# A change to a kernel

A Trainium2 kernel in Tile. Each change is traced through the code before it is run; then its result is given, and at the end why.

## The inputs

From the reference program:

~~~python
D_MODEL = 2048
BATCH = 1
SEQ = 256
DEPTH = 1
GRID_W = 64
CTX_LEN = 256
DA_HEADS = 8
DA_DH = 64
DA_DV = 2 * DA_DH
GLA_HEADS = 4
GLA_DK = 128
GLA_DV = 256
GLA_RANK = 16
GLA_TAU = 16.0
GLA_CHUNK = 64
PEER_HEADS = 8
PEER_NKEYS = 128
PEER_NEXP = PEER_NKEYS * PEER_NKEYS
PEER_DQ = 256
PEER_TOPK = 16
PEER_TOK_BLOCK = 128
Q_BLOCK = 128
ROPE_BASE = 10000.0
EPS = 1e-6
DA_QK_W = DA_HEADS * 2 * DA_DH
DA_V_W = DA_HEADS * DA_DV
GLA_QK_W = GLA_HEADS * GLA_DK
GLA_V_W = GLA_HEADS * GLA_DV
IN_WIDTHS = (DA_QK_W, DA_QK_W, DA_V_W, GLA_QK_W, GLA_QK_W, GLA_V_W, GLA_V_W, 2 * GLA_RANK, D_MODEL, D_MODEL)
IN_W = sum(IN_WIDTHS)
kernel_name = 'hybrid_diffattn_gla_peer_dit_block'
_drawn_inputs = setup_inputs
def setup_inputs(seed: int = 0) -> dict:
    key = jax.random.key(seed)
    ks = list(jax.random.split(key, 32))
    nrm = lambda shape, s: jax.random.normal(ks.pop(), shape, jnp.float32) * s
    D = D_MODEL
    return {
        'x': nrm((BATCH, SEQ, D), 1.0),
        'c': nrm((BATCH, D), 1.0),
        'ctx': nrm((BATCH, CTX_LEN, D), 1.0),
        'c_ctx': nrm((D,), 1.0),
        'ada_w': nrm((DEPTH, D, 6 * D), 0.5 * D ** -0.5),
        'ada_b': nrm((DEPTH, 6 * D), 0.01),
        'norm1_g': 1.0 + nrm((DEPTH, D), 0.02),
        'norm2_g': 1.0 + nrm((DEPTH, D), 0.02),
        'w_in': nrm((DEPTH, D, IN_W), D ** -0.5),
        'da_qn_g': 1.0 + nrm((DEPTH, DA_DH), 0.02),
        'da_kn_g': 1.0 + nrm((DEPTH, DA_DH), 0.02),
        'da_lam_q1': nrm((DEPTH, DA_DH), 0.1),
        'da_lam_k1': nrm((DEPTH, DA_DH), 0.1),
        'da_lam_q2': nrm((DEPTH, DA_DH), 0.1),
        'da_lam_k2': nrm((DEPTH, DA_DH), 0.1),
        'da_subln_g': 1.0 + nrm((DEPTH, DA_DV), 0.02),
        'gla_w2_f': nrm((DEPTH, GLA_RANK, GLA_QK_W), GLA_RANK ** -0.5),
        'gla_b_f': nrm((DEPTH, GLA_QK_W), 0.1),
        'gla_w2_b': nrm((DEPTH, GLA_RANK, GLA_QK_W), GLA_RANK ** -0.5),
        'gla_b_b': nrm((DEPTH, GLA_QK_W), 0.1),
        'gla_norm_g': 1.0 + nrm((DEPTH, GLA_DV), 0.02),
        'w_br_a': nrm((DEPTH, DA_V_W, D), DA_V_W ** -0.5),
        'w_br_b': nrm((DEPTH, GLA_V_W, D), GLA_V_W ** -0.5),
        'w_out': nrm((DEPTH, D, D), D ** -0.5),
        'peer_wq': nrm((DEPTH, D, PEER_HEADS * PEER_DQ), D ** -0.5),
        'peer_keys': nrm((DEPTH, PEER_HEADS, 2, PEER_NKEYS, PEER_DQ // 2), (PEER_DQ // 2) ** -0.5),
        'peer_u': nrm((DEPTH, PEER_NEXP, D), D ** -0.5),
        'peer_v': nrm((DEPTH, PEER_NEXP, D), 1.0),
    }
def setup_inputs(seed=0):
    import zlib
    import numpy as np
    out = dict(_drawn_inputs(seed))
    spreads = {}
    factors = {'norm1_g': 4.56,
     'da_qn_g': 8.0,
     'da_kn_g': 8.0,
     'da_lam_q1': 8.0,
     'da_lam_k1': 7.496,
     'da_lam_q2': 200.0,
     'da_lam_k2': 4.628,
     'da_subln_g': 180.339,
     'gla_b_f': 5.594,
     'gla_b_b': 5.371,
     'gla_norm_g': 18.993,
     'norm2_g': 21.846}
    for name, (base, spread) in spreads.items():
        noise = np.random.default_rng([zlib.crc32(name.encode()), seed]).standard_normal(out[name].shape)
        drawn = base * np.exp(spread * noise) if base else spread * noise
        out[name] = __import__('jax').numpy.asarray(drawn.astype(out[name].dtype))
    for name, factor in factors.items():
        out[name] = (out[name] * factor).astype(out[name].dtype)
    return out
~~~

## The kernel

This version passes the check below. Parts that the changes do not touch are left out, as marked.

~~~python
from contextlib import ExitStack
import concourse.bass as bass
import concourse.tile as tile
from concourse import mybir
from concourse._compat import with_exitstack
F32 = mybir.dt.float32
F32R = mybir.dt.float32r
U32 = mybir.dt.uint32
AF = mybir.ActivationFunctionType
OP = mybir.AluOpType
AX = mybir.AxisListType
PSUM = bass.MemoryType.PSUM
DRAM = bass.MemoryType.DRAM
D = 2048
T = 256
KT = 16
EPS = 1e-6
FMAX = 3.0e38
NGA = 8
NADA1, NADA2 = 28, 51
G0, G1 = 14, 46
C_ID, C_IOTA, C_SEL, C_END0 = 0, 128, 256, 258
# ... lines 23 to 26 left out
class Stream:
    def __init__(self, nc, pool, blocks, nraw, nsplit, look, on_pool=(), whole=()):
        self.nc, self.pool, self.blocks, self.on_pool, self.whole = nc, pool, blocks, on_pool, whole
        self.nraw, self.nsplit, self.look = nraw, nsplit, look
        self.raw, self.parts = {}, {}
        self.i = self.d = self.s = 0
        self.pend = []
    def later(self, f):
        self.pend.append(f)
    def flush(self):
        while self.pend:
            self.pend.pop(0)()
    def load_to(self, n):
        while self.d < min(n, len(self.blocks)):
            r = self.pool.tile([128, 1024], F32, name="wraw", bufs=self.nraw)
            self.nc.sync.dma_start(r, self.blocks[self.d])
            self.raw[self.d] = r
            self.d += 1
    def split_to(self, n):
        nc = self.nc
        while self.s < min(n, len(self.blocks)):
            self.load_to(self.s + self.nraw)
            r = self.raw.pop(self.s)
            if self.s in self.whole:
                self.parts[self.s] = (r, None)
                self.s += 1
                continue
            hi = self.pool.tile([128, 1024], F32R, name="whi", bufs=self.nsplit)
            lo = self.pool.tile([128, 1024], F32R, name="wlo", bufs=self.nsplit)
            nc.scalar.activation(hi, r, AF.Copy)
            e = nc.gpsimd if self.s in self.on_pool else nc.vector
            e.tensor_tensor(lo, r, hi.bitcast(F32), OP.subtract)
            self.parts[self.s] = (hi, lo)
            self.s += 1
        self.load_to(self.s + self.nraw)
    def next(self):
        self.split_to(self.i + self.look)
        p = self.parts.pop(self.i)
        self.i += 1
        self.flush()
        return p
class Jobs:
    def __init__(self):
        self.lanes = {}
    def add(self, lane, gen, wait=1):
        self.lanes.setdefault(lane, []).append([wait, gen])
    def tick(self, n=1):
        for lane in list(self.lanes.values()):
            if lane:
                j = lane[0]
                j[0] -= n
                if j[0] <= 0:
                    try:
                        j[0] = next(j[1]) or 1
                    except StopIteration:
                        lane.pop(0)
    def limit(self, lane, n):
        while len(self.lanes.get(lane, ())) > n:
            self.tick()
    def drain(self):
        while any(self.lanes.values()):
            self.tick()
@with_exitstack
def block_kernel(ctx, tc, a, out, dbg=None):
    nc = tc.nc
    ctx.enter_context(tc.manual_schedule())
    V, S, G, PE = nc.vector, nc.scalar, nc.gpsimd, nc.tensor
    cst = ctx.enter_context(tc.tile_pool(name="cst", bufs=1))
    wpool = ctx.enter_context(tc.tile_pool(name="wpool", bufs=1))
    dram = ctx.enter_context(tc.tile_pool(name="dram", bufs=1, space=DRAM))
    wa, br = (lambda i: [a["w_a"][2 * i], a["w_a"][2 * i + 1]]), (lambda i: [a["w_br"][i]])
    blocks, on_pool = [], set()
    for i in range(49 + NGA):
# ... lines 100 to 111 left out
    W = Stream(nc, wpool, blocks, 3, 3, 2, on_pool)
    jobs = Jobs()
    ccols = cst.tile([128, 2, KT], F32)
    nc.sync.dma_start(ccols, a["ccols"])
    K0 = cst.tile([128, C_END0], F32)
    ident = K0[:, C_ID:C_ID + 128]
    eps = cst.tile([128, 1], F32)
    V.memset(eps, EPS)
    one = cst.tile([128, 1], F32)
    V.memset(one, 1.0)
    def rsqrt(pool, v, shape, name, ytag=None, ttag=None):
        y = pool.tile(shape, F32, name=name + "y", tag=ytag or name + "y", bufs=1)
        t = pool.tile(shape, F32, name=name + "t", tag=ttag or name + "t", bufs=1)
        S.activation(t, v, AF.Ln, bias=eps[:, 0:1])
        S.activation(y, t, AF.Exp, scale=-0.5)
        V.scalar_tensor_tensor(t, v, EPS, y, op0=OP.add, op1=OP.mult)
        V.scalar_tensor_tensor(t, t, -0.5, y, op0=OP.mult, op1=OP.mult)
        V.scalar_tensor_tensor(y, t, 1.5, y, op0=OP.add, op1=OP.mult)
        return y
    def explog():
        S.preload_act_table_set("natural_log_exp_and_others")
    def split(hi, lo, x):
        S.activation(hi, x, AF.Copy)
        V.tensor_tensor(lo, x, hi.bitcast(F32), OP.subtract)
    nlam = cst.tile([128, 1], F32)
    mid = ExitStack()
    hpool = mid.enter_context(tc.tile_pool(name="hpool", bufs=1))
    H = hpool.tile([128, 2, KT, 512], F32R)
    scd = dram.tile([16, 128], F32)
    P = hpool.tile([128, P_END], F32)
    gcols = hpool.tile([128, 64], F32)
    gpart = hpool.tile([128, 64, 2], F32)
    pst = ExitStack()
    ps = pst.enter_context(tc.tile_pool(name="ps1", bufs=1, space=PSUM))
    def sp(name):
        return ps.tile([128, 512], F32, name="sp", bufs=5)
    with ExitStack() as st:
        p0 = st.enter_context(tc.tile_pool(name="p0", bufs=1))
        whole = {i for i in range(64) if i % 8 in (2, 5)}
        crow = p0.tile([16, 128], F32, name="crow", tag="sq", bufs=2)
        nc.scalar.dma_start(crow, a["c_row"])
        A = Stream(nc, p0, [a["ada1"][i] for i in range(64)], 5, 4, 3, (), whole)
# ... lines 154 to 156 left out
        gs1 = p0.tile([128, KT, 2], F32)
        ada1 = p0.tile([128, 32, 2], F32)
        o2048 = p0.tile([128, 128], F32)
        G.memset(o2048, 1.0 / 2048)
        xs = p0.tile([128, KT, 512], F32)
        sc = p0.tile([128, 2, KT], F32)
        cm = p0.tile([128, KT, 128], F32R)
        G.memset(cm.bitcast(F32), 0.0)
        cf = p0.tile([128, KT, 4], F32)
# ... lines 166 to 177 left out
        tot = p0.tile([128, 512], F32)
        def cols_job(g):
# ... lines 180 to 183 left out
            yield 1
            c = slice(4 * g, 4 * g + 4)
            V.tensor_tensor(ada1[:, c], acols[:, c],
                            P[:, P_ADAB:P_ADAB + 32][:, c, None].to_broadcast([128, 4, 2]), OP.add)
            if g >= 4:
                k0 = 4 * g - 16
                V.scalar_tensor_tensor(gs1[:, k0:k0 + 4], ada1[:, c], 1.0,
                                       P[:, P_N1 + k0:P_N1 + k0 + 4][:, :, None].to_broadcast([128, 4, 2]),
                                       op0=OP.add, op1=OP.mult)
                jobs.add("h", h_job(k0), 1)
        def h_job(k0):
            while normed[0] < k0 + 4:
                yield 1
            for n in range(6):
                if n < 4:
                    k = k0 + n
                    for s, c0 in ((1, 0), (0, 256)):
                        V.tensor_scalar(xs[:, k, c0:c0 + 256], xs[:, k, c0:c0 + 256], gs1[:, k, s:s + 1],
                                        ada1[:, k, s:s + 1], op0=OP.mult, op1=OP.add)
                if 1 <= n < 5:
                    S.activation(H[:, 0, k0 + n - 1], xs[:, k0 + n - 1], AF.Copy)
                if n >= 2:
                    k = k0 + n - 2
                    V.tensor_tensor(H[:, 1, k], xs[:, k], H[:, 0, k].bitcast(F32), OP.subtract)
                yield 1
        def norm_job():
            for k in range(0, KT, 4):
                nc.sync.dma_start(xs[:, k:k + 4, 0:256], a["ctx_t"][:, k:k + 4])
                nc.sync.dma_start(xs[:, k:k + 4, 256:512], a["x_t"][:, k:k + 4])
                yield 1
            yield 2
            for k in range(KT):
                if k == 0:
                    S.activation(tot, xs[:, 0], AF.Square)
                else:
                    sq = p0.tile([128, 512], F32, name="sq", bufs=2)
# ... lines 220 to 225 left out
            yield 2
            for k in range(0, KT, 2):
                G.tensor_tensor(xs[:, k:k + 2], xs[:, k:k + 2],
                                rstd[:, None, :].to_broadcast([128, 2, 512]), OP.mult)
                normed[0] = k + 2
                yield 1
        def lam_job():
            lamv = p0.tile([128, 4, 64], F32, name="lamv", tag="sq", bufs=2)
            nc.sync.dma_start(lamv, a["lam"][None].to_broadcast([128, 4, 64]))
            yield 4
            lsum = p0.tile([128, 2], F32)
            for i in range(2):
                V.scalar_tensor_tensor(lamv[:, 2 * i], lamv[:, 2 * i], 1.0, lamv[:, 2 * i + 1],
                                       op0=OP.mult, op1=OP.mult, accum_out=lsum[:, i:i + 1])
            S.activation(lsum, lsum, AF.Exp)
            V.tensor_tensor(nlam, lsum[:, 1:2], lsum[:, 0:1], OP.subtract)
            V.tensor_scalar(nlam, nlam, -0.2, None, op0=OP.add)
            yield
        jobs.add("norm", norm_job(), 1)
        jobs.add("norm", lam_job(), 1)
        for g in (0, 4, 1, 5, 2, 6, 3, 7):
            acc = ps.tile([128, 512], F32, name="acc", bufs=3)
            for q in range(8):
                hi, lo = A.next()
                for j in range(2):
                    k = q * 2 + j
                    c = slice(j * 512, (j + 1) * 512)
                    if lo is None:
                        PE.matmul(acc[0:4], cf[:, k], hi[:, c], start=False, stop=(k == KT - 1))
                    else:
                        PE.matmul(acc, cm[:, k], hi[:, c], start=(k == 0), stop=False)
                        PE.matmul(acc, cm[:, k], lo[:, c], start=False, stop=(k == KT - 1))
                jobs.tick()
            rows[g] = p0.tile([4, 512], F32, name="rows", bufs=1)
# ... lines 260 to 270 left out
    ypool = yst.enter_context(tc.tile_pool(name="ypool", bufs=1))
    o256 = ypool.tile([128, 128], F32)
    V.memset(o256, 1.0 / 256)
    YA = ypool.tile([128, 2, 8, 256], F32R)
    glr = ypool.tile([32, 512], F32)
    in2 = ExitStack()
    handoff = yst.enter_context(tc.tile_pool(name="handoff", bufs=1))
    ade = []
    def ada2_job(apool, i0, i1, wait):
        for q in range(2):
            cb = apool.tile([128, 1024], F32, name="cb")
            nc.sync.dma_start(cb, scd.rearrange("a b -> (a b)")[None, q * 1024:(q + 1) * 1024].to_broadcast([128, 1024]))
            for i in range(i0, i1):
                r = apool.tile([128, 1024], F32, name="a2", bufs=3)
# ... lines 285 to 289 left out
            while ade:
                ada2_sum(*ade.pop(0))
                yield 1
        c = slice(i0, i1)
        V.tensor_tensor(gcols[:, c], gpart[:, c, 0], gpart[:, c, 1], OP.add)
        V.tensor_tensor(gcols[:, c], gcols[:, c], P[:, P_ADAB + 32:P_ADAB + 96][:, c], OP.add)
    def ada2_sum(cb, i, q, r):
        V.scalar_tensor_tensor(r, r, 1.0, cb, op0=OP.mult, op1=OP.mult, accum_out=gpart[:, i, q:q + 1])
    def product(c0, n, out_, rhs=None, nk=KT):
        acc = ps.tile([128, 512], F32, name="acc", bufs=3)
        for k in range(nk):
            if k % 8 == 0:
                hi, lo = W.next()
            h = hi[:, (k % 8) * 128:(k % 8) * 128 + 128]
            l = lo[:, (k % 8) * 128:(k % 8) * 128 + 128]
            src = H if rhs is None else rhs
            mh, ml = src[:, 0, k, c0:c0 + n], src[:, 1, k, c0:c0 + n]
            PE.matmul(acc[:, :n], h, mh, start=(k == 0), stop=False)
            PE.matmul(acc[:, :n], h, ml, start=False, stop=False)
            PE.matmul(acc[:, :n], l, mh, start=False, stop=(k == nk - 1))
            if (k + 1) % (1024 // n) == 0:
                jobs.tick()
        W.later(lambda: out_(acc))
    def da_values(pool, vt, vh, vl):
        p = sp("vt")
        for b in range(4):
            PE.transpose(p[:, b * 128:(b + 1) * 128], vt[:, b * 128:(b + 1) * 128], ident)
        yield 1
        S.activation(vh, p, AF.Copy)
        yield 1
        V.tensor_tensor(vl, p, vh.bitcast(F32), OP.subtract)
        yield
    def newton(t, v, y):
        V.scalar_tensor_tensor(t, v, EPS, y, op0=OP.add, op1=OP.mult)
        V.scalar_tensor_tensor(t, t, -0.5, y, op0=OP.mult, op1=OP.mult)
        V.scalar_tensor_tensor(y, t, 1.5, y, op0=OP.add, op1=OP.mult)
    def da_head(pool, j, tq, sq, sk, vh, vl):
# ... lines 327 to 333 left out
        rk = pool.tile([128, 512], F32, name="rk", tag="sk", bufs=2)
        tk_ = pool.tile([128, 512], F32, name="rkt", tag="sw", bufs=1)
        rq = pool.tile([128, 4], F32, name="rq", bufs=2)
        tq_ = pool.tile([128, 4], F32, name="rqt", bufs=2)
# ... lines 338 to 346 left out
        sw = pool.tile([128, 2, 256], F32, name="sw", bufs=1)
# ... lines 348 to 354 left out
        mx = pool.tile([128, 4], F32, name="mx", bufs=2)
        z = pool.tile([128, 4], F32, name="z", bufs=2)
        r = pool.tile([128, 4], F32, name="r", bufs=2)
        ah = pool.tile([128, 4, 256], F32R, name="ah", bufs=1)
        al = pool.tile([128, 4, 256], F32R, name="al", bufs=1)
        sc, pt = {}, {}
        def scores(b):
            for m in range(2):
                s = sc[b, m] = sp("s")
                PE.matmul(s, tq[m * 64:m * 64 + 64, 512 + b * 128:640 + b * 128],
                          tq[m * 64:m * 64 + 64, 0:512], start=True, stop=True)
        def maxima(b):
            for m in range(2):
                V.reduce_max(mx[:, 2 * b + m:2 * b + m + 1], sc[b, m], axis=AX.X)
            c = slice(2 * b, 2 * b + 2)
            V.scalar_tensor_tensor(mx[:, c], mx[:, c], -1.0, rq[:, c], op0=OP.mult, op1=OP.mult)
        def exps(b):
            pt[b] = pool.tile([128, 2, 512], F32, name="pt", bufs=2)
            for m in range(2):
                i = 2 * b + m
                S.activation(pt[b][:, m], sc[b, m], AF.Exp, bias=mx[:, i:i + 1], scale=rq[:, i:i + 1],
                             accum_out=z[:, i:i + 1])
        def combine(b):
            c, p = 2 * b, pt[b]
            V.reciprocal(r[:, c:c + 2], z[:, c:c + 2])
            V.tensor_tensor(r[:, c + 1:c + 2], r[:, c + 1:c + 2], nlam, OP.mult)
            V.tensor_scalar(p[:, 0], p[:, 0], r[:, c:c + 1], None, op0=OP.mult)
            V.scalar_tensor_tensor(p[:, 0], p[:, 1], r[:, c + 1:c + 2], p[:, 0], op0=OP.mult, op1=OP.add)
        def turn(b):
            p = sp("at")
            for k in range(4):
                PE.transpose(p[:, k * 128:(k + 1) * 128], pt[b][:, 0, k * 128:(k + 1) * 128], ident)
            return p.rearrange("p (k q) -> p k q", k=4)
# ... lines 388 to 399 left out
        exps(1)
        c0, c1 = slice(0, 128), slice(128, 256)
        S.activation(ah[:, :, c0], p0, AF.Copy)
        yield 1
# ... lines 404 to 413 left out
    def da_out(pool, j, ah, al, vh, vl):
        o = sp("o")[:, 0:256]
        for k in range(4):
            c = slice(k * 128, (k + 1) * 128)
            PE.matmul(o, vh[:, c], ah[:, k], start=(k == 0), stop=False)
            PE.matmul(o, vh[:, c], al[:, k], start=False, stop=False)
            PE.matmul(o, vl[:, c], ah[:, k], start=False, stop=(k == 3))
        yield 1
        so = pool.tile([128, 256], F32, name="so", bufs=1)
        S.activation(so, o, AF.Square)
        og = pool.tile([128, 256], F32, name="og", bufs=1)
# ... lines 425 to 427 left out
        PE.matmul(pm, o128, so, start=True, stop=True)
        yield 1
        y = pool.tile([128, 256], F32, name="oy", bufs=1)
        t = pool.tile([128, 256], F32, name="ot", bufs=1)
        v = pool.tile([128, 256], F32, name="ov", tag="so", bufs=1)
# ... lines 433 to 446 left out
    def da_units(pool, j):
        t = {}
        def v_out(acc):
            vt = ev.tile([128, 512], F32, name="vt", bufs=2)
            S.activation(vt, acc, AF.Copy)
            jobs.limit("db", 0)
            t["vh"] = pool.tile([128, 512], F32R, name="vh", bufs=2)
            t["vl"] = pool.tile([128, 512], F32R, name="vl", bufs=2)
            jobs.add("dv", da_values(pool, vt, t["vh"], t["vl"]), 1)
        def k_out(acc):
            jobs.limit("da", 1)
            t["tq"] = pool.tile([128, 768], F32, name="tq", bufs=2)
            t["sk"] = pool.tile([128, 512], F32, name="sk", bufs=2)
            S.activation(t["sk"], acc, AF.Square)
            S.activation(t["tq"][:, 0:512], acc, AF.Copy, scale=P[:, P_KG:P_KG + 1])
        def q_out(acc):
            t["sq"] = pool.tile([128, 256], F32, name="sq", bufs=2)
            S.activation(t["sq"], acc[:, 0:256], AF.Square)
            S.activation(t["tq"][:, 512:768], acc[:, 0:256], AF.Copy, scale=P[:, P_QG:P_QG + 1])
            jobs.add("da", da_head(pool, j, t["tq"], t["sq"], t["sk"], t["vh"], t["vl"]), 1)
        product(0, 512, v_out)
        product(0, 512, k_out)
        product(256, 256, q_out)
    def gla_head(pool, h, kt, qt, vts, gr):
        def big(name, tag):
            return pool.tile([128, 512], F32, name=name, tag=tag, bufs=2)
        vn = pool.tile([128, 4, 256], F32, name="vn", bufs=1)
        bcol = [P[:, c + h:c + h + 1] for c in (P_BF, P_BB)]
        z, e, la, bt, pv = {}, {}, {}, {}, {}
        def values(u):
            pv[u] = sp("vn")
            for b in range(4):
                PE.transpose(pv[u][:, b * 128:(b + 1) * 128], vts[u][:, b * 128:(b + 1) * 128], ident)
        def values_copy(u):
            S.activation(vn[:, :, u * 128:(u + 1) * 128], pv[u].rearrange("p (b v) -> p b v", b=4), AF.Copy)
        def gate_in(d):
            z[d] = sp("z")
            PE.matmul(z[d], w2[:, d, h * 128:(h + 1) * 128], glr, start=True, stop=True)
        def gate_exp(d):
            e[d] = big("e", "X")
            S.activation(e[d], z[d], AF.Abs, bias=bcol[d])
            S.activation(e[d], e[d], AF.Exp, scale=-1.0)
        def gate_min(d):
            la[d] = big("la", "Y")
            V.tensor_scalar(la[d], z[d], bcol[d], 0.0, op0=OP.add, op1=OP.min)
        def gate_ln(d):
            S.activation(e[d], e[d], AF.Ln, bias=one[:, 0:1])
        def gate_sum(d):
            V.tensor_tensor(la[d], la[d], e[d], OP.subtract)
            bt[d] = pool.tile([128, 512], F32, name="bt", bufs=2)
            r = slice(None, None, 1 if d == 0 else -1)
            V.tensor_tensor_scan(bt[d][:, r], KG[:, C_SMF:C_SMF + 512], la[d][:, r], 0.0, op0=OP.mult, op1=OP.add)
        qi, ki, ks, dec = {}, {}, {}, {}
        def decays(d):
            b3 = bt[d].rearrange("p (c t) -> p c t", c=8)
            last = b3[:, :, 63:64] if d == 0 else b3[:, :, 0:1]
            qi[d] = pool.tile([128, 256], F32, name="q_in", bufs=2)
            ki[d] = pool.tile([128, 256], F32, name="k_in", bufs=2)
            dec[d] = pool.tile([128, 8], F32, name="de", bufs=2)
            ks[d] = big("k_st", "X")
            S.activation(qi[d], bt[d][:, 256:512], AF.Exp, scale=1.0 / 16)
            S.activation(ki[d], bt[d][:, 256:512], AF.Exp, scale=-1.0 / 16)
            S.activation(dec[d][:, :, None], last, AF.Exp, scale=1.0 / 16)
            V.tensor_tensor(ks[d].rearrange("p (c t) -> p c t", c=8), last.to_broadcast([128, 8, 64]), b3,
                            OP.subtract)
        def state_exp(d):
            S.activation(ks[d], ks[d], AF.Exp, scale=1.0 / 16)
            V.tensor_tensor(qi[d], qi[d], qt, OP.mult)
            V.tensor_tensor(ki[d], ki[d], kt[:, 256:512], OP.mult)
        def state_in(d):
            V.tensor_tensor(ks[d], ks[d], kt, OP.mult)
        am = pool.tile([128, 2, 2, 128], F32, name="am", bufs=1)
        att = {}
        def inner(d):
            if d == 0:
                att[0] = sp("att").rearrange("p (d b i) -> p d b i", d=2, b=2)
            for b in range(2):
                c = slice(b * 128, (b + 1) * 128)
                PE.matmul(att[0][:, d, b], ki[d][:, c], qi[d][:, c], start=True, stop=True)
        def inner_mask():
            for d in range(2):
                m = KG[:, (C_MF, C_MB)[d]:(C_MF, C_MB)[d] + 128].bitcast(U32)
                V.copy_predicated(am[:, d], m[:, None, :].to_broadcast([128, 2, 128]), att[0][:, d])
            V.tensor_tensor(am[:, 0], am[:, 0], am[:, 1], OP.add)
        kn, pk = {}, {}
        def turn(d):
            pk[d] = sp("kn")
            for b in range(4):
                c = slice(b * 128, (b + 1) * 128)
                PE.transpose(pk[d][:, c], ks[d][:, c], ident)
        def turn_copy(d):
            kn[d] = big("kn", "Y")
            S.activation(kn[d], pk[d], AF.Copy)
        order = {0: list(range(8)), 1: [3, 2, 1, 0, 7, 6, 5, 4]}
        states, cur, pst_ = {0: {}, 1: {}}, {}, {}
        def state_mm(d, i0):
            p = pst_[d, i0] = [sp("st") for _ in range(2)]
            for i in range(i0, min(i0 + 4, 7)):
                b, r = divmod(order[d][i], 2)
                PE.matmul(p[r][:, b % 2 * 256:b % 2 * 256 + 256], kn[d][r * 64:r * 64 + 64, b * 128:(b + 1) * 128],
                          vn[r * 64:r * 64 + 64, b], start=True, stop=True)
        def state_up(d, i0, n):
            for i in range(i0, i0 + n):
# ... lines 550 to 555 left out
                new = pool.tile([128, 256], F32, name="S", bufs=10)
# ... lines 557 to 622 left out
        for u in range(2):
            for b in range(2):
                PE.matmul(o[:, u * 256 + b * 128:u * 256 + b * 128 + 128], vn[:, 2 + b, u * 128:(u + 1) * 128],
                          am[:, 0, b], start=first, stop=False, skip_group_check=True)
                first = False
            for d in range(2):
                for c in range(4):
                    PE.matmul(o[:, u * 256 + c * 64:u * 256 + c * 64 + 64],
                              states[d][4 + c][:, u * 128:(u + 1) * 128], qi[d][:, c * 64:c * 64 + 64],
                              start=False, stop=(d == 1 and c == 3), skip_group_check=True)
        yield 1
        so = big("gso", "X")
# ... lines 635 to 644 left out
        y = pool.tile([128, 256], F32, name="gry", tag="k_in", bufs=2)
        t = pool.tile([128, 256], F32, name="grt", tag="k_in", bufs=2)
        S.activation(t, pm, AF.Ln, bias=eps[:, 0:1])
        S.activation(y, t, AF.Exp, scale=-0.5)
        yield 1
        newton(t, pm, y)
        V.tensor_tensor(og, og, y[:, None, :].to_broadcast([128, 2, 256]), OP.mult)
        yield 1
        yh, yl = (YB[:, i, 2 * h:2 * h + 2] for i in range(2))
        S.activation(yh, og, AF.Copy)
        yield 1
        V.tensor_tensor(yl, og, yh.bitcast(F32), OP.subtract)
        yield
    def gla_units(h, start):
        t = {"v": []}
        def k_out(acc):
            t["k"] = ev.tile([128, 512], F32, name="kt", bufs=2)
            S.activation(t["k"], acc, AF.Copy)
        def v_out(acc):
            vt = ev.tile([128, 512], F32, name="vt", bufs=2)
            S.activation(vt, acc, AF.Copy)
            t["v"].append(vt)
        def q_out(acc):
            t["q"] = ev.tile([128, 256], F32, name="qt", bufs=2)
            S.activation(t["q"], acc[:, 0:256], AF.Copy, scale=128.0 ** -0.5)
            t["r"] = ev.tile([128, 2, 256], F32, name="gr", bufs=2)
        def r_out(u, acc):
            S.activation(t["r"][:, u], acc[:, 0:256], AF.Copy)
            if u:
                S.activation(t["r"], t["r"], AF.Silu)
                explog()
                start(h, t["k"], t["q"], t["v"], t["r"])
        product(0, 512, k_out)
        product(0, 512, v_out)
        product(0, 512, v_out)
        product(256, 256, q_out)
        product(256, 256, lambda acc: r_out(0, acc))
        product(256, 256, lambda acc: r_out(1, acc))
    explog()
    with tc.tile_pool(name="dapool", bufs=1) as pool:
        K = pool.tile([128, C_END], F32)
        nc.sync.dma_start(K, a["consts"])
        o128 = pool.tile([128, 128], F32)
        V.memset(o128, 1.0 / 128)
        sub8 = pool.tile([128, 1], F32)
        V.tensor_scalar(sub8, P[:, P_SUB:P_SUB + 1], 0.8, None, op0=OP.mult)
        jobs.add("ada", ada2_job(pool, 0, NADA1, (3,)), 1)
        product(0, 512, lambda acc: S.activation(glr, acc[0:32], AF.Copy))
        for j in range(8):
            da_units(pool, j)
        held = []
        gla_units(0, lambda *t: held.append(t))
        W.flush()
        jobs.drain()
    ypool2 = yst.enter_context(tc.tile_pool(name="ypool2", bufs=1))
    YB = ypool2.tile([128, 2, 8, 256], F32R)
    gpool = in2.enter_context(tc.tile_pool(name="gpool", bufs=1))
    KG = gpool.tile([128, C_END2], F32)
    nc.sync.dma_start(KG, a["consts2"])
    w2 = gpool.tile([32, 2, 512], F32)
    V.memset(w2, 0.0)
    nc.sync.dma_start(w2[0:16, 0, :], a["w2f"])
    nc.sync.dma_start(w2[16:32, 1, :], a["w2b"])
    def gla_start(*t):
        jobs.limit("gla", 0)
        jobs.add("gla", gla_head(gpool, *t))
    ag = ExitStack()
    apool = ag.enter_context(tc.tile_pool(name="apool", bufs=1, side="right"))
    jobs.add("ada", ada2_job(apool, NADA1, NADA2, (2,)), 1)
    gla_start(*held[0])
    for h in range(1, 4):
        gla_units(h, gla_start)
    jobs.limit("ada", 0)
    ag.close()
    gapool = yst.enter_context(tc.tile_pool(name="gapool", bufs=1, side="right"))
    GA = {}
    def gate(m):
        def out_(acc):
            GA[m] = gapool.tile([128, 256], F32, name="ga", bufs=NGA + 2)
            S.activation(GA[m], acc[:, 0:256], AF.Copy)
        product(256, 256, out_)
    for m in range(NGA):
        gate(m)
    jobs.drain()
    if dbg:
        dbg("YA", YA.bitcast(F32).rearrange("p a k t -> p (a k t)"))
        dbg("YB", YB.bitcast(F32).rearrange("p a k t -> p (a k t)"))
        dbg("gcols", gcols[:, 0:NADA2])
        if dbg.upto == 1:
            in2.close()
            pst.close()
            yst.close()
            mid.close()
            return
    in2.close()
    ap2 = ExitStack()
    jobs.add("ada", ada2_job(ap2.enter_context(tc.tile_pool(name="apool2", bufs=1)), NADA2, 64, (5,)))
    with tc.tile_pool(name="mpool", bufs=1) as pool:
        for m in range(16):
            if m + NGA < 16:
                gate(m + NGA)
            t = {}
            def a_out(acc, m=m, t=t):
                ga = GA.pop(m)
                S.activation(ga, ga, AF.Sigmoid)
                t["z"] = pool.tile([128, 256], F32, name="zt", bufs=2)
                V.tensor_tensor(t["z"], acc[:, 0:256], ga, OP.mult)
            def g_out(acc, t=t):
                t["g"] = pool.tile([128, 256], F32, name="gb", bufs=2)
                S.activation(t["g"], acc[:, 0:256], AF.Sigmoid)
            def b_out(acc, m=m, t=t):
                V.tensor_tensor(t["g"], acc[:, 0:256], t["g"], OP.mult)
                V.tensor_tensor(t["z"], t["z"], t["g"], OP.add)
                split(H[:, 0, m, 0:256], H[:, 1, m, 0:256], t["z"])
            product(0, 256, a_out, YA, 8)
            product(256, 256, g_out)
            product(0, 256, b_out, YB, 8)
        W.flush()
        jobs.drain()
    ap2.close()
    yst.close()
    x2d = dram.tile([128, KT, T], F32)
    tab = ctx.enter_context(tc.tile_pool(name="tab", bufs=1, side="right"))
    h2st = ExitStack()
    hp2 = h2st.enter_context(tc.tile_pool(name="hp2", bufs=1, side="right"))
    I1T = tab.tile([128, T], F32)
    I2T = tab.tile([128, T], F32)
    GT = tab.tile([128, T], F32)
    g2 = tab.tile([128, KT], F32)
    H2 = hp2.tile([128, 2, KT, T], F32R)
    V.tensor_copy(g2, gcols[:, 48:64])
    with tc.tile_pool(name="xpool", bufs=1) as pool:
        x2 = pool.tile([128, KT, T], F32)
        nc.scalar.dma_start(x2, a["x_t"])
        gs2 = pool.tile([128, KT], F32)
        V.scalar_tensor_tensor(gs2, gcols[:, 32:48], 1.0, P[:, P_N2:P_N2 + 16], op0=OP.add, op1=OP.mult)
        o2048 = pool.tile([128, 128], F32)
        V.memset(o2048, 1.0 / 2048)
        tot = pool.tile([128, T], F32)
        sq = {}
        def x_out(m, acc):
            V.scalar_tensor_tensor(x2[:, m], acc[:, 0:256], gcols[:, m:m + 1], x2[:, m], op0=OP.mult, op1=OP.add)
            if m == 0:
                S.activation(tot, x2[:, m], AF.Square)
            else:
                sq[m] = pool.tile([128, T], F32, name="sq", bufs=2)
                S.activation(sq[m], x2[:, m], AF.Square)
                if m < KT - 1:
                    G.tensor_tensor(tot, tot, sq[m], OP.add)
        explog()
        for m in range(KT):
            product(0, 256, lambda acc, m=m: x_out(m, acc))
        W.flush()
        W.split_to(W.i + 3)
        nc.scalar.dma_start(x2d, x2)
        ss = sp("ss")[:, 0:256]
        PE.matmul(ss, o2048, tot, start=True, stop=False)
        PE.matmul(ss, o2048, sq[KT - 1], start=False, stop=True)
        rs = rsqrt(pool, ss, [128, T], "n2")
        hs = {}
        for k in range(KT + 1):
            if k < KT:
                h = pool.tile([128, T], F32, name="hs", bufs=4)
                sh = gcols[:, 16 + k:17 + k]
                V.scalar_tensor_tensor(h, x2[:, k], gs2[:, k:k + 1], rs, op0=OP.mult, op1=OP.mult)
                if k % 2:
                    S.activation(h, h, AF.Identity, bias=sh)
                    S.activation(H2[:, 0, k], h, AF.Copy)
                    G.tensor_tensor(H2[:, 1, k], h, H2[:, 0, k].bitcast(F32), OP.subtract)
                else:
                    S.activation(H2[:, 0, k], h, AF.Identity, bias=sh)
                    hs[k] = h, sh
            if k - 1 in hs:
                h, sh = hs.pop(k - 1)
                V.scalar_tensor_tensor(H2[:, 1, k - 1], h, sh, H2[:, 0, k - 1].bitcast(F32),
                                       op0=OP.add, op1=OP.subtract)
    mid.close()
    if dbg:
        dbg("h2", H2.bitcast(F32).rearrange("p a k t -> p (a k t)"))
    NB = 32
    act_a = ctx.enter_context(tc.tile_pool(name="act_a", bufs=1))
    A0 = act_a.tile([128, 128 - NB, T], F32)
    tst = ExitStack()
    tk = tst.enter_context(tc.tile_pool(name="tk", bufs=1))
    keys = tk.tile([128, 16, 128], F32)
    nc.scalar.dma_start(keys, a["keys_t"])
    top = tk.tile([128, 2, 128], F32)
    I1 = tk.tile([128, 2, 128], F32)
    I2 = tk.tile([128, 2, 128], F32)
    io16 = K0[:, C_IOTA:C_IOTA + 16]
    def best16(vals, idx, x):
        V.max(vals[:, 0:8], x)
        V.max_index(idx[:, 0:8], vals[:, 0:8], x)
        V.match_replace(out=x, in_to_replace=vals[:, 0:8], in_values=x, imm_value=-FMAX)
        V.max(vals[:, 8:16], x)
        V.max_index(idx[:, 8:16], vals[:, 8:16], x)
    def score(h, q):
        p = sp("sc")
        for i in range(2):
            for b in range(2):
                PE.matmul(p[:, (2 * b + i) * 128:(2 * b + i) * 128 + 128], q[i][:, b * 128:(b + 1) * 128],
                          keys[:, 2 * h + i], start=True, stop=True)
        yield 1
        s = tk.tile([128, 4, 128], F32, name="s", bufs=6)
        S.activation(s.rearrange("p a k -> p (a k)"), p, AF.Copy)
        jobs.add("route", route(h, s), 1)
        yield
    def route(h, s):
        for b in range(2):
            v = tk.tile([128, 2, 16], F32, name="v", bufs=2)
            iu = tk.tile([128, 2, 16], U32, name="iu", bufs=2)
            il = tk.tile([128, 2, 16], F32, name="il", bufs=2)
            for i in range(2):
                best16(v[:, i], iu[:, i], s[:, 2 * b + i])
                yield 1
            V.tensor_copy(il, iu)
            cand = tk.tile([128, 16, 16], F32, name="cand", bufs=2)
            V.tensor_tensor(cand, v[:, 0][:, :, None].to_broadcast([128, 16, 16]),
                            v[:, 1][:, None, :].to_broadcast([128, 16, 16]), OP.add)
            tv = top[:, b, 16 * h:16 * h + 16]
            pos = tk.tile([128, 16], U32, name="pos", bufs=2)
            best16(tv, pos, cand.rearrange("p a b -> p (a b)"))
            yield 2
            pu = tk.tile([128, 2, 16], U32, name="pu", bufs=2)
            pf = tk.tile([128, 2, 16], F32, name="pf", bufs=2)
            V.tensor_scalar(pu[:, 0], pos, 4, None, op0=OP.logical_shift_right)
            V.tensor_scalar(pu[:, 1], pos, 15, None, op0=OP.bitwise_and)
            V.tensor_copy(pf, pu)
            for i, dst in ((0, I1), (1, I2)):
                oh = tk.tile([128, 16, 16], F32, name="oh", bufs=2)
                V.tensor_tensor(oh, pf[:, i][:, :, None].to_broadcast([128, 16, 16]),
                                io16[:, None, :].to_broadcast([128, 16, 16]), OP.is_equal)
                V.tensor_tensor(oh, oh, il[:, i][:, None, :].to_broadcast([128, 16, 16]), OP.mult)
                V.reduce_sum(dst[:, b, 16 * h:16 * h + 16], oh, axis=AX.X)
                yield 1
    def weigh():
        yield 2
        t4 = top.rearrange("p b (h k) -> p b h k", h=8)
        m = tk.tile([128, 2, 8], F32, name="m")
        V.tensor_copy(m[:, :, :, None], t4[:, :, :, 0:1])
        V.tensor_tensor(t4, t4, m[:, :, :, None].to_broadcast([128, 2, 8, 16]), OP.subtract)
        yield 2
        S.activation(top, top, AF.Exp)
        yield 2
        z = tk.tile([128, 2, 8], F32, name="z")
        V.reduce_sum(z, t4, axis=AX.X)
        V.reciprocal(z, z)
        V.tensor_tensor(t4, t4, z[:, :, :, None].to_broadcast([128, 2, 8, 16]), OP.mult)
        yield 3
        p = sp("tt")
        p2 = sp("tt")
        for b in range(2):
            PE.transpose(p[:, b * 128:(b + 1) * 128], I1[:, b], ident)
            PE.transpose(p[:, 256 + b * 128:256 + (b + 1) * 128], I2[:, b], ident)
            PE.transpose(p2[:, b * 128:(b + 1) * 128], top[:, b], ident)
        S.activation(I1T, p[:, 0:256], AF.Copy)
        S.activation(I2T, p[:, 256:512], AF.Copy)
        S.activation(GT, p2[:, 0:256], AF.Copy)
        yield
    for h in range(8):
        qs = []
        def q_out(acc, h=h, qs=qs):
            q = tk.tile([128, 256], F32, name="q", bufs=4)
            S.activation(q, acc[:, 0:256], AF.Copy)
            qs.append(q)
            if len(qs) == 2:
                jobs.limit("route", 4)
                jobs.add("score", score(h, qs))
        if h == 0:
            acc = [ps.tile([128, 512], F32, name="acc", bufs=3)[:, 0:256] for i in range(2)]
            for k0, units in ((0, (0, 1)), (8, (0,)), (8, (1,))):
                w = [(i, W.next()) for i in units]
                for k in range(8):
                    c = slice(k * 128, (k + 1) * 128)
                    for i, (hi, lo) in w:
                        PE.matmul(acc[i], hi[:, c], H2[:, 0, k0 + k], start=(k0 + k == 0), stop=False)
                        PE.matmul(acc[i], lo[:, c], H2[:, 0, k0 + k], start=False, stop=False)
                        PE.matmul(acc[i], hi[:, c], H2[:, 1, k0 + k], start=False, stop=(k0 + k == KT - 1))
            W.later(lambda acc=acc, q_out=q_out: [q_out(o) for o in acc])
        else:
            for i in range(2):
                product(0, 256, q_out, H2)
    W.flush()
    jobs.limit("score", 0)
    jobs.add("route", weigh())
    A1 = None
    pool = None
    park = dram.tile([(G1 - G0) // 2, 128, 512], F32)
    def act(i, n=1):
        t, j = (A0, i) if i < 128 - NB else (A1, i - 128 + NB)
        return t[:, j:j + n].rearrange("p a t -> p (a t)")
    def experts_in(i0, out_):
        acc = ps.tile([128, 512], F32, name="acc", bufs=3)
        for i in range(2):
            o = acc[:, i * 256:(i + 1) * 256]
            for k in range(KT):
                if k % 8 == 0:
                    hi, lo = W.next()
                c = slice((k % 8) * 128, (k % 8) * 128 + 128)
                PE.matmul(o, hi[:, c], H2[:, 0, k], start=(k == 0), stop=False)
                PE.matmul(o, hi[:, c], H2[:, 1, k], start=False, stop=False)
                PE.matmul(o, lo[:, c], H2[:, 0, k], start=False, stop=(k == KT - 1))
                if k % 4 == 3:
                    jobs.tick()
        W.later(lambda: out_(i0, acc))
    def out_first(i, acc):
        S.activation(act(i, 2), acc, AF.Gelu)
    def out_park(i, acc):
        t = pool.tile([128, 512], F32, name="gelu")
        S.activation(t, acc, AF.Gelu)
        nc.scalar.dma_start(park[(i - G0) // 2], t)
    def out_last(i, acc):
        t = pool.tile([128, 512], F32, name="gelu")
        S.activation(t, acc, AF.Gelu)
        V.tensor_tensor(act(i, 2), act(i, 2), t, OP.mult)
    def fetch():
        for j in range((G1 - G0) // 2):
            t = pool.tile([128, 512], F32, name="back")
            nc.sync.dma_start(t, park[j])
            yield 4
            V.tensor_tensor(act(G0 + 2 * j, 2), act(G0 + 2 * j, 2), t, OP.mult)
            yield 4
    iota = K0[:, C_IOTA:C_IOTA + 128]
    def gains(pool, n):
        oh1, oh2, gp = {}, {}, {}
        def marks1(t0):
            oh1[t0] = pool.tile([128, n, 128], F32, name="oh1", bufs=3)
            V.tensor_tensor(oh1[t0], iota[:, None, :].to_broadcast([128, n, 128]),
                            I1T[:, t0:t0 + n][:, :, None].to_broadcast([128, n, 128]), OP.is_equal)
        def marks2(t0):
            oh2[t0] = pool.tile([128, n, 128], F32, name="oh2", bufs=2)
            for t in range(n):
                G.tensor_scalar(oh2[t0][:, t], iota, I2T[:, t0 + t:t0 + t + 1], None, op0=OP.is_equal)
                S.activation(oh1[t0][:, t], oh1[t0][:, t], AF.Copy, scale=GT[:, t0 + t:t0 + t + 1])
        def join(t0):
            o1, o2 = oh1.pop(t0), oh2.pop(t0)
            p = gp[t0] = sp("G")[:, 0:n * 128].rearrange("p (t i) -> p t i", t=n)
            for t in range(n):
                PE.matmul(p[:, t], o2[:, t], o1[:, t], start=True, stop=True)
        def apply(t0):
            p = gp.pop(t0)
            v = A0[:, 0:G0, t0:t0 + n].rearrange("p i t -> p t i")
            V.tensor_tensor(v, v, p[:, :, 0:G0], OP.mult)
            for t, n0, n1 in ((A0, G0, 128 - NB), (A1, 128 - NB, 128)):
                v = t[:, max(n0 - 128 + NB, 0) if t is A1 else n0:n1 if t is A0 else NB, t0:t0 + n]
                V.tensor_copy(v.rearrange("p i t -> p t i"), p[:, :, n0:n1])
        for m in range(T // n + 3):
            for f, lag in ((marks1, 0), (apply, 3), (join, 2), (marks2, 1)):
                if 0 <= m - lag < T // n:
                    f((m - lag) * n)
            yield 1
    for i in range(0, G0, 2):
        experts_in(i, out_first)
    W.flush()
    jobs.drain()
    tst.close()
    act_b = ctx.enter_context(tc.tile_pool(name="act_b", bufs=1))
    A1 = act_b.tile([128, NB, T], F32)
    with tc.tile_pool(name="gpool", bufs=1, side="right") as pool:
        jobs.add("gains", gains(pool, 2))
        for i in range(G0, G1, 2):
            experts_in(i, out_park)
        W.flush()
        jobs.drain()
    with tc.tile_pool(name="lpool", bufs=1, side="right") as pool:
        jobs.add("fetch", fetch())
        for i in range(G1, 128, 2):
            experts_in(i, out_last)
        W.flush()
    h2st.close()
    pst.close()
    ps = ctx.enter_context(tc.tile_pool(name="ps2", bufs=1, space=PSUM))
    pool = ctx.enter_context(tc.tile_pool(name="vpool", bufs=1, side="right"))
    banks = [ps.tile([128, 512], F32, name=f"y{n}") for n in range(8)]
    acc = [b[:, c:c + 256] for b in banks for c in (0, 256)]
    x2 = pool.tile([128, KT, T], F32)
    nc.scalar.dma_start(x2, x2d)
    parts = {}
    def part(i):
        hi = pool.tile([128, T], F32R, name="ahi", bufs=3)
        lo = pool.tile([128, T], F32R, name="alo", bufs=3)
        split(hi, lo, act(i))
        parts[i] = (hi, lo)
    part(0)
    for i in range(128):
        if i + 1 < 128:
            part(i + 1)
        ah, al = parts.pop(i)
        for q in range(2):
            hi, lo = W.next()
            for m in range(8 * q, 8 * q + 8):
                c = slice((m % 8) * 128, (m % 8) * 128 + 128)
                for n, (w, m_) in enumerate(((hi, ah), (hi, al), (lo, ah))):
                    PE.matmul(acc[m], w[:, c], m_, start=(i == 0 and n == 0 and m % 2 == 0),
                              stop=(i == 127 and n == 2), skip_group_check=True)
                if i == 127 and m % 2:
                    for o in (m - 1, m):
                        y = pool.tile([128, T], F32, name="y", bufs=4)
                        V.scalar_tensor_tensor(y, acc[o], g2[:, o:o + 1], x2[:, o], op0=OP.mult, op1=OP.add)
                        nc.sync.dma_start(out[o], y)
def layout(i):
    import numpy as np
    A = {k: np.asarray(v) for k, v in i.items()}
    c = np.ascontiguousarray
    def ktiles(w):
        n = w.shape[1] // 128
        return w.reshape(-1, 8, 128, n, 128).transpose(3, 0, 2, 1, 4).reshape(n, -1, 128, 1024)
    def cols(v):
        return v.reshape(-1, 128).T
    r = {}
    ada = A["ada_w"][0]
    r["ada1"] = c(ada[:, :4096].reshape(8, 2, 128, 2, 4, 512).transpose(4, 3, 0, 2, 1, 5).reshape(64, 128, 1024))
    r["ada2"] = c(ada[:, 4096:].T.reshape(64, 128, 2048))
    w = A["w_in"][0]
    at, offs = 0, {}
    for nme, n in (("dq", 1024), ("dk", 1024), ("dv", 1024), ("gq", 512), ("gk", 512), ("gv", 1024),
                   ("gr", 1024), ("glr", 32), ("ga", 2048), ("gb", 2048)):
        offs[nme] = at
        at += n
    starts = [offs["glr"]]
    for j in range(8):
        starts += [offs[n] + 128 * j for n in ("dv", "dk", "dq")]
    for h in range(4):
        starts += [offs["gk"] + 128 * h, offs["gv"] + 256 * h, offs["gv"] + 256 * h + 128,
                   offs["gq"] + 128 * h, offs["gr"] + 256 * h, offs["gr"] + 256 * h + 128]
    starts += [offs["ga"] + 128 * m for m in range(16)] + [offs["gb"] + 128 * m for m in range(16)]
    w = np.concatenate([w[:, s:s + 128] for s in starts], 1)
    r["w_a"] = c(ktiles(w).reshape(162, 128, 1024))
    r["w_br"] = c(np.stack([ktiles(A["w_br_a"][0])[:, 0], ktiles(A["w_br_b"][0])[:, 0]], 1).reshape(32, 128, 1024))
    r["w_o"] = c(ktiles(A["w_out"][0]).reshape(32, 128, 1024))
    r["w_q"] = c(ktiles(A["peer_wq"][0]).reshape(32, 128, 1024))
# ... lines 1076 to 1083 left out
    r["w2f"], r["w2b"] = c(A["gla_w2_f"][0]), c(A["gla_w2_b"][0])
    two = lambda v: np.concatenate([v, v])[:, None]
    r["params"] = c(np.concatenate([
        cols(A["norm1_g"][0]), cols(A["norm2_g"][0]), cols(A["ada_b"][0]), two(A["da_qn_g"][0]),
        two(A["da_kn_g"][0]), cols(A["da_subln_g"][0]), cols(A["gla_b_f"][0]), cols(A["gla_b_b"][0]),
        cols(A["gla_norm_g"][0])], 1))
    k0, k, kg = (np.zeros((128, n), np.float32) for n in (C_END0, C_END, C_END2))
    p = np.arange(128)
    k0[:, C_ID:C_ID + 128] = np.eye(128)
    k0[:, C_IOTA:C_IOTA + 128] = p[None]
    k0[:, C_SEL:C_SEL + 2] = p[:, None] % 2 == np.arange(2)[None]
    same = p[:, None] // 64 == p[None] // 64
    k[:, C_B64:C_B64 + 128] = same / 64
# ... lines 1097 to 1106 left out
    k[:, C_SIN:C_SIN + 256] = np.sin(ang) * np.where(p % 32 < 16, -1, 1)[:, None]
    r["consts0"], r["consts"], r["consts2"] = k0, k, kg
    return r
def kernel(**inputs):
# ... lines 1111 to 1113 left out
    arrays = layout(inputs)
    nc = bacc.Bacc("TRN2", target_bir_lowering=False, num_devices=1)
    a = {n: nc.dram_tensor(n, v.shape, mybir.dt.from_np(v.dtype), kind="ExternalInput").ap()
         for n, v in arrays.items()}
    out = nc.dram_tensor("out", (KT, 128, T), F32, kind="ExternalOutput").ap()
# ... lines 1119 to 1123 left out
~~~

## The check

Each version is built for the chip and then run in the instruction-level simulator with its race detector on. The run must end, and the outputs must be finite and agree with the reference within bounds. A version can fail by a data race, a semaphore race, a deadlock, NaN or inf, wrong values, a read of memory that it has not written, or a refusal by the build. The simulator fills memory that was never written with NaN and refuses most reads of bytes that still belong to an earlier tile. Tile gives a tile its slot at its first write; tiles of one tag take their slots in the order in which the code first writes them, while other ready work may be reordered; a deadlock over slots is found when the kernel is built. The race detector takes semaphore waits and drains, with what follows from them, as order. Queue order serves between TensorE's matmuls and transposes, except in the row-tile case below; on another engine it does not order a compute instruction's write after an earlier compute instruction's read, whatever the distance. It also counts as data races, when nothing orders them, two engines on one PSUM bank and 32-partition quadrant, reads included; two matmuls from different row tiles of one tiling mode into one bank and quadrant; and two Pool instructions in which different Q7 cores both read or both write the same 16 partitions, the cores being counted from each operand's start partition. A wait on an engine's compute instruction covers its earlier compute instructions. Most reads of SBUF or PSUM bytes last written under another tensor's name are refused, padding included.

## Change 1, to the kernel above

~~~diff
--- before.py
+++ after.py
@@ -795,14 +795,14 @@
         for m in range(KT):
             product(0, 256, lambda acc, m=m: x_out(m, acc))
         W.flush()
-        W.split_to(W.i + 3)
         nc.scalar.dma_start(x2d, x2)
         ss = sp("ss")[:, 0:256]
         PE.matmul(ss, o2048, tot, start=True, stop=False)
         PE.matmul(ss, o2048, sq[KT - 1], start=False, stop=True)
         rs = rsqrt(pool, ss, [128, T], "n2")
+        W.split_to(W.i + 3)
         hs = {}
-        for k in range(KT + 1):
+        def norm2(k):
             if k < KT:
                 h = pool.tile([128, T], F32, name="hs", bufs=4)
                 sh = gcols[:, 16 + k:17 + k]
@@ -818,6 +818,22 @@
                 h, sh = hs.pop(k - 1)
                 V.scalar_tensor_tensor(H2[:, 1, k - 1], h, sh, H2[:, 0, k - 1].bitcast(F32),
                                        op0=OP.add, op1=OP.subtract)
+        qacc = [ps.tile([128, 512], F32, name="acc", bufs=3)[:, 0:256] for i in range(2)]
+        def queries(k0, w):
+            for k in range(k0, k0 + 8):
+                c = slice((k - k0) * 128, (k - k0) * 128 + 128)
+                for i, (hi, lo) in w:
+                    PE.matmul(qacc[i], hi[:, c], H2[:, 0, k], start=(k == 0), stop=False)
+                    PE.matmul(qacc[i], lo[:, c], H2[:, 0, k], start=False, stop=False)
+                    PE.matmul(qacc[i], hi[:, c], H2[:, 1, k], start=False, stop=(k == KT - 1))
+        for k in range(11):
+            norm2(k)
+        queries(0, [(i, W.next()) for i in range(2)])
+        W.split_to(W.i + 2)
+        for k in range(11, KT + 1):
+            norm2(k)
+        for i in range(2):
+            queries(8, [(i, W.next())])
     mid.close()
     if dbg:
         dbg("h2", H2.bitcast(F32).rearrange("p a k t -> p (a k t)"))
@@ -911,16 +927,7 @@
                 jobs.limit("route", 4)
                 jobs.add("score", score(h, qs))
         if h == 0:
-            acc = [ps.tile([128, 512], F32, name="acc", bufs=3)[:, 0:256] for i in range(2)]
-            for k0, units in ((0, (0, 1)), (8, (0,)), (8, (1,))):
-                w = [(i, W.next()) for i in units]
-                for k in range(8):
-                    c = slice(k * 128, (k + 1) * 128)
-                    for i, (hi, lo) in w:
-                        PE.matmul(acc[i], hi[:, c], H2[:, 0, k0 + k], start=(k0 + k == 0), stop=False)
-                        PE.matmul(acc[i], lo[:, c], H2[:, 0, k0 + k], start=False, stop=False)
-                        PE.matmul(acc[i], hi[:, c], H2[:, 1, k0 + k], start=False, stop=(k0 + k == KT - 1))
-            W.later(lambda acc=acc, q_out=q_out: [q_out(o) for o in acc])
+            W.later(lambda q_out=q_out: [q_out(o) for o in qacc])
         else:
             for i in range(2):
                 product(0, 256, q_out, H2)
~~~

### Trace

1. The diff, hunk by hunk.
- Hunk 1: `W.split_to(W.i + 3)` moves from before the `x2d` store to after `rsqrt`. It touches the tags `wraw`, `whi` and `wlo` (3 slots each) on ScalarE, VectorE or GpSimd, and the sync queue. The `k` loop becomes `norm2(k)` with the same body.
- Hunk 2: two PSUM tiles `qacc` (tag `acc`, bufs=3, columns 0:256) and `queries(k0, w)` are added inside `xpool`. The order is `norm2(0..10)`, `queries(0)`, `W.split_to(W.i + 2)`, `norm2(11..16)`, then two `queries(8)` calls.
- Hunk 3: the `h == 0` matmuls are removed, and the deferred `q_out` now reads `qacc`.

2. Does each matmul get the same weight block as before? Let n be `W.i` after the 16 output products.
- Old code: units `(0,(0,1)), (8,(0,)), (8,(1,))` took block n for acc0 and n+1 for acc1 at k 0..7, then n+2 for acc0 and n+3 for acc1 at k 8..15.
- New code: `queries(0, [(i, W.next()) for i in range(2)])` takes n and n+1, and the last loop takes n+2 for i=0 and n+3 for i=1.
- No other `W.next()` is printed between the old and new positions, so the stream order holds. The construction of `blocks` is left out, and the diff does not change it.
- The column slice `(k - k0) * 128` gives 0:128 at k=0, 896:1024 at k=7, 0:128 at k=8 and 896:1024 at k=15. This equals the old `k * 128` over a local k.
- The pairing of blocks, columns and `H2` slices is unchanged.

3. Is every `H2` slice written, in code order, before a matmul reads it?
- For odd k, `norm2(k)` writes `H2[:, 0, k]` on ScalarE and `H2[:, 1, k]` on GpSimd.
- For even k, `norm2(k)` writes `H2[:, 0, k]` and stores `hs[k]`. The low part is written in `norm2(k + 1)` through `if k - 1 in hs`.
- After `range(11)`, high parts exist for 0..10. Low parts exist for 1, 3, 5, 7, 9 and, delayed, for 0, 2, 4, 6, 8. `queries(0)` reads k 0..7 only, all covered.
- `hs[10]` stays pending and `norm2(11)` pops it. `norm2(15)` writes both parts of 15 and the low part of 14. `norm2(16)` finds no 15 in `hs`.
- `queries(8)` comes after `range(11, KT + 1)`, so 8..15 are complete when read.

4. Can the `hs` slots jam across the inserted block? The tag has 4 slots. `h` of k=10 is released by the VectorE subtract in `norm2(11)`, and its slot is wanted again only at k=14. Between `norm2(10)` and `norm2(11)` only splits, raw loads and matmuls are traced, and none of them writes an `hs` tile. `norm2(11)` needs the slot of k=7, whose readers are already issued.

5. Do the split slots deadlock with 3 `whi` and 3 `wlo`? Write n=0.
- The last product's second `next()` ran `split_to(i + 2)` at i=-1, so block 0 is already split.
- `split_to(W.i + 3)` splits 1 and 2, which take the slots of blocks -2 and -1. Their matmuls belong to product m=15, already issued and dependent on nothing later.
- The first `next()` calls `split_to(2)` and the second `split_to(3)`. Both do nothing, so the comprehension holds blocks 0 and 1 without asking for a fourth slot.
- `queries(0)` issues its 48 matmuls, then `split_to(W.i + 2)` is `split_to(4)`, which splits block 3 into the slot of block 0. It waits for those matmuls. They need `H2` k 0..7, written by `norm2(0..8)`, which precede this split on ScalarE, VectorE and GpSimd. No cycle forms.
- `norm2(11..16)` queues behind that split. This is a stall that ends when TensorE finishes block 0.
- `next()` at i=2 calls `split_to(4)` and does nothing. `queries(8)` on block 2 is issued.
- `next()` at i=3 calls `split_to(5)`, and block 4 takes the slot of block 1, read last in `queries(0)`.
- At h=1, `next()` at i=4 splits block 5 into the slot of block 2, whose matmuls are issued.
Every reuse waits on readers that sit earlier in the code.

6. Do the raw loads still have slots? `load_to(self.s + self.nraw)` keeps blocks s..s+2 loaded. Each new load takes the slot of block s-1, whose split readers are traced just before it. Moving the first `split_to` later delays its splits and the sync-queue loads, and nothing in `rsqrt` or the `ss` matmuls reads them. `ss` needs `tot` and `sq[15]`, both produced by `W.flush()` ahead of it.

7. PSUM slots and accumulation flags.
- `ps1` has `sp` at 5 banks and `acc` at 3, 8 in total, and `qacc` reuses the tag with the same shape and bufs.
- The previous `acc` tiles are products m=13, 14 and 15, all read by `x_out` by the time of `W.flush()`. `qacc[0]` and `qacc[1]` are first written in that order and take freed slots.
- Each is a full 512-column fp32 tile, so each owns a bank. The Trainium skill, PSUM — Partial Sum Buffer, states that a matmul with the first flag clears the written-bits of the bank that holds its output, on the 32-partition quadrants it writes, and only of that bank. The `start=(k == 0)` of `qacc[1]` therefore leaves the bits of `qacc[0]` alone.
- The group stays open between `queries(0)` and `queries(8)`, and no other matmul is traced in that gap. `stop=(k == KT - 1)` falls on the third matmul of k=15.

8. When are the `qacc` tiles read, and does the third `acc` slot suffice?
- At h=0 only `W.later` runs. At h=1, `product` names a new `acc`, and its first `W.next()` calls `flush()`, which runs `q_out` on both tiles before the first matmul writes the new `acc`.
- The new tile takes the third slot. The next product takes the slot of `qacc[0]`, already copied by ScalarE.
- The lambda binds `q_out=q_out`, which carries `h=0` and its own `qs`. `qacc` is not rebound, and `ps` stays `ps1` until `pst.close()` much later.
- The pending list is empty during the four `W.next()` calls in `xpool`, so their flushes emit nothing.
- `o` already has 256 columns, and `acc[:, 0:256]` of it is the same view as before.

9. Do pool lifetimes conflict? `qacc` lives in `ps`, the weights in `wpool` (held by `ctx`), and `H2` in `hp2` (closed at `h2st.close()`). None belongs to `xpool` or `mid`, so their closing frees nothing the moved matmuls use. `gcols`, read by `norm2`, belongs to `hpool`, and `mid.close()` still follows the last `norm2`. No SBUF tile is added.

10. Operands and ordering. The matmuls keep float32r `hi`, `lo` and `H2` in SBUF with an fp32 PSUM output of 256 columns. The removed block held no ticks or manual waits, and Tile derives the waits from the accesses. The GpSimd subtracts, and any `on_pool` splits, all start at partition 0, so each core keeps its own 16 partitions. The accumulation order per tile is the same, so the values match.

11. Weighing. No fault was found in the printed lines. The riskiest new access is the split of block 3 in the middle of the norm loop, which overwrites the slot of block 0 and blocks ScalarE until TensorE releases it. It is closed by `for k in range(11): norm2(k)` and `queries(0, ...)` standing before `W.split_to(W.i + 2)`, so everything TensorE needs is already ahead in the queues. The version is expected to pass.

Verdict before the run: it passes the check (chance of passing: 93 in 100).

### Result

The version passed the check.

## Why change 1 passed

A near version read memory that it had not written, or went out of bounds:

~~~text
RuntimeError: Attempt to read data for sbuf tensor top_10437 (id: 1490) accessed memory that's potentially conflicting with
  - YB_3957 (line 700, id: 656)
~~~

From that version to this one:

~~~diff
--- before.py
+++ after.py
@@ -928,5 +928,5 @@
                 jobs.add("score", score(h, qs))
         if h == 0:
-            W.later(lambda: [q_out(o) for o in qacc])
+            W.later(lambda q_out=q_out: [q_out(o) for o in qacc])
         else:
             for i in range(2):
~~~

The most fragile place is the deferred evacuation of `qacc`. At `h == 0` the code only queues a lambda with `W.later`. It runs in the `flush()` of the next `W.next()`, inside the first `product` of h=1, after `def q_out(acc, h=h, qs=qs)` has been executed again. The deciding rule comes from the code: a default argument is bound when the lambda is made, while a free name is looked up at the call. `lambda q_out=q_out:` keeps head 0's function.

The near version lacks that default, so both `qacc` tiles go to head 1's `q_out`. Its `qs` reaches length 2 and `score(1, qs)` is queued with head 0's queries. Head 1's own products raise the length to 3 and 4, and `len(qs) == 2` does not fire again. `route(0, s)` is never queued, so `top[:, b, 0:16]` stays unwritten.

`weigh` reads all 8 heads of `top`. The message refuses a read of `top_10437` on bytes of `YB_3957`, whose pool `yst.close()` had freed. It names no instruction; the reader is likely `V.tensor_copy(m[:, :, :, None], t4[:, :, :, 0:1])`.

The slot risk is closed by `queries(0, ...)` preceding `W.split_to(W.i + 2)`; another order is not run. The simulator pass settles nothing about the chip.

The trace in hindsight. Step 8 decided it: "The lambda binds `q_out=q_out`" is the line whose loss broke the near version. Step 11 ranked the block 3 split as riskiest and left this binding out.

Two statements are false. Step 5 says `H2` k 0..7 is "written by `norm2(0..8)`"; `norm2(0..7)` completes it, since `norm2(7)` writes both parts of 7 and the low part of 6. The conclusion stands. Step 6 says `tot` and `sq[15]` are "both produced by `W.flush()`". That flush runs only `x_out` of m=15, which writes `sq[15]` and skips the add under `if m < KT - 1`. `tot` is last written by `x_out` of m=14, flushed inside product m=15. Both are still written before `ss`.

Step 2 rested on the left-out construction of `blocks`; step 10 holds whatever the left-out `on_pool` set contains, since `split_to` passes whole 128-partition tiles. The pass settles, for the simulator, the block pairing; the absence of a slot cycle in steps 4 to 6 is settled by the build.

To carry over. When a change rewrites a callback that is deferred out of a loop iteration, find the call that flushes it and check that each per-iteration name is bound as a default argument, or is local to a function called for that iteration, as `m` is in `gate(m)`. Then count that every slice of the shared result tile still has a writer.
